# A change to a kernel

A Trainium2 kernel in raw Bass. Each change is traced through the code before it is run; then its result is given, and at the end why.

## The inputs

From the reference program:

~~~python
D_MODEL = 1024
BATCH = 1
SEQ = 512
DEPTH = 2
N_A_LAYERS = DEPTH // 2
N_B_LAYERS = DEPTH - N_A_LAYERS
GDN_HEADS = 8
GDN_DK = 128
GDN_DV = 128
D_QK = GDN_HEADS * GDN_DK
D_VA = GDN_HEADS * GDN_DV
GDN_CONV_CH = 2 * D_QK + D_VA
GDN_IN = 2 * D_QK + 2 * D_VA + 2 * GDN_HEADS
CONV_WIDTH = 4
CHUNK = 64
MLA_HEADS = 8
Q_LORA = 512
KV_LORA = 256
D_NOPE = 128
D_ROPE = 64
D_V = 128
ROPE_THETA = 10000.0
Q_BLOCK = 128
N_EXPERTS = 64
TOP_K = 8
N_GROUPS = 8
TOPK_GROUPS = 4
D_EXPERT = 256
D_SHARED = 256
ROUTED_SCALE = 2.5
EXPERT_BLOCK = 128
DN_ALPHA = (2 * DEPTH) ** 0.25
DN_BETA = (8 * DEPTH) ** -0.25
EPS = 1e-6
LN_EPS = 1e-5
F32 = jnp.float32
kernel_name = 'yoco_gdn_mla_moe_deepnorm'
~~~

The reference program's inputs, by name, type and shape:

~~~text
x: float32 [1, 512, 1024]
a_w_in: float32 [1, 1024, 4112]
a_conv_w: float32 [1, 4, 3072]
a_A_log: float32 [1, 8]
a_dt_bias: float32 [1, 8]
a_onorm_w: float32 [1, 128]
a_w_out: float32 [1, 1024, 1024]
b_w_dq: float32 [1, 1024, 512]
b_qnorm_w: float32 [1, 512]
b_w_uq: float32 [1, 512, 1536]
b_w_o: float32 [1, 1024, 1024]
kv_w_dkv: float32 [1024, 320]
kv_norm_w: float32 [256]
kv_w_ukv: float32 [256, 2048]
ln1_g: float32 [2, 1024]
ln1_b: float32 [2, 1024]
ln2_g: float32 [2, 1024]
ln2_b: float32 [2, 1024]
moe_w_router: float32 [2, 1024, 64]
moe_router_bias: float32 [2, 64]
moe_w_gate: float32 [2, 64, 1024, 256]
moe_w_up: float32 [2, 64, 1024, 256]
moe_w_down: float32 [2, 64, 256, 1024]
moe_ws_gate: float32 [2, 1024, 256]
moe_ws_up: float32 [2, 1024, 256]
moe_ws_down: float32 [2, 256, 1024]
~~~

## The kernel

This version passes the check below. Parts that the changes do not touch are left out, as marked.

~~~python
from contextlib import ExitStack
import numpy as np
import concourse.bass as bass
from concourse import mybir
F32 = mybir.dt.float32
F32R = mybir.dt.float32r
U32 = mybir.dt.uint32
I32 = mybir.dt.int32
ALU = mybir.AluOpType
ACT = mybir.ActivationFunctionType
AX = mybir.AxisListType
P = 128
T = 512
TT = T // P
D = 1024
KD = D // P
H = 8
HG = 4
CONV = 4
N_QKV = 3 * H
# ... lines 21 to 28 left out
GROUPS = 8
# ... lines 30 to 33 left out
SLOTS_IN_RING = 12
# ... lines 35 to 37 left out
UNIT = 2048
# ... lines 39 to 43 left out
CH_GU = 4
# ... lines 45 to 47 left out
EPS = 1e-6
LN_EPS = 1e-5
NEG = -3.0e38
SUB = 32
QUADS = P // SUB
# ... lines 53 to 73 left out
        self.sem, self.base = sem, 0
def build(nc, a, out):
    ctx = ExitStack()
    with ctx:
# ... lines 78 to 85 left out
        bank = [ctx.enter_context(nc.psum_tensor(f"bank{i}", [P, 512], F32)) for i in range(8)]
# ... lines 87 to 90 left out
        ring, ring_r = sb_both("ring", [P, SLOTS_IN_RING, UNIT])
# ... lines 92 to 94 left out
        ident = const[:, C_ID, :]
# ... lines 96 to 99 left out
        def heads(ap):
            return ap.rearrange("p (h q) -> p h q", q=P)
# ... lines 102 to 115 left out
        qkv_ready = sem("qkv_ready")
        qkv_w_hi = sem("qkv_w_hi")
        qkv_w_lo = sem("qkv_w_lo")
# ... lines 119 to 138 left out
        def flat(w):
# ... lines 140 to 207 left out
        def loaded(n):
            slot, turn_no, _ = place[n]
            done = sum(1 for m in in_slot[slot][:turn_no] if not isinstance(m, tuple))
            return slot_loaded[slot].sem, LOADED * (done + 1)
# ... lines 212 to 217 left out
        def load_units(sp, lo, hi):
            for n in range(lo, hi):
                view, width, _, _ = units[n]
                if slot_free(n):
                    used, value = slot_free(n)
                    sp.wait_ge(used.sem, value)
# ... lines 224 to 247 left out
        def act_copy_transposed(act, tt):
            for half in range(2):
                n = 2 * tt + half
                act.wait_ge(tr_ready.sem, tr_ready.base + n + 1)
                nc.scalar.copy(hT[:, half * 4:half * 4 + 4, tt * P:(tt + 1) * P], heads(bank[n % 2][:, :])).then_inc(tr_copied.sem, 1)
# ... lines 253 to 262 left out
        def act_rows(act, tt):
            for half in range(2):
                n = 2 * tt + half
                act.wait_ge(hT_ready.sem, hT_ready.base + n + 1)
                nc.scalar.copy(hT[:, half * 4:half * 4 + 4, tt * P:(tt + 1) * P], heads(bank[6 + half][:, :])).then_inc(hT_copied.sem, 1)
# ... lines 268 to 289 left out
        def dve_layer_norm(v, tt, stats, gain, bias):
# ... lines 291 to 299 left out
            nc.vector.scalar_tensor_tensor(out=r, in0=r, scalar=s[:, 14:15], in1=bias[:, :], op0=ALU.mult, op1=ALU.add).then_inc(ln_done.sem, 1)
# ... lines 301 to 317 left out
        SYSTEMS = TT * H
        BLOCK = SUB * SYSTEMS
# ... lines 320 to 323 left out
        lower = ring[:, 9, 0:BLOCK].rearrange("p (i j) -> p i j", j=SUB)
        solved = ring[:, 9, BLOCK:2 * BLOCK].rearrange("p (i c) -> p i c", c=SUB)
        X_sys, Y_sys = ring[:, 8, 0:BLOCK], ring[:, 9, 0:BLOCK]
        X_packed = ring[:, 8, BLOCK:2 * BLOCK].rearrange("p (c m) -> p c m", m=SYSTEMS)
        Y_packed = ring[:, 9, BLOCK:2 * BLOCK].rearrange("p (i m) -> p i m", m=SYSTEMS)
        sdec = ring[:, 8, 0:H * P].rearrange("p (h q) -> p h q", q=P)
        o_sq8 = ring[:, 9, 0:H * P].rearrange("p (h q) -> p h q", q=P)
        def quad(b):
            return slice(SUB * b, SUB * b + SUB)
        proj = ExitStack()
        w_ab = sb("w_ab", [P, KD, 2 * H], scope=proj)
        conv_rows = sb("conv_rows", [CONV * N_QKV, P], scope=proj)
        conv_w = sb("conv_w", [P, CONV, N_QKV], scope=proj)
# ... lines 337 to 340 left out
        squares = conv_out
        hT_h = sb("hT_h", [P, KD, T], F32R, scope=proj)
        hT_l = sb("hT_l", [P, KD, T], F32R, scope=proj)
        qkv_h = sb("qkv_h", [P, 2, KD // 2, P], F32R, scope=proj)
        qkv_l = sb("qkv_l", [P, 2, KD // 2, P], F32R, scope=proj)
        gate_in = sb("gate_in", [P, TT, H], scope=proj)
        gate_abs = sb("gate_abs", [P, TT, H], scope=proj)
        one_row = sb("one_row", [P, 2 * H - 1 + P], scope=proj)
        sums = sb("sums", [P, T], scope=proj)
        sum_cols = sb("sum_cols", [P, TT, H], scope=proj)
        gcol_neg = sb("gcol_neg", [P, TT, H], scope=proj)
        sq_sys = sb("sq_sys", [P, SUB], scope=proj)
        gain_sys = sb("gain_sys", [P, SUB], scope=proj)
        beta_sys = sb("beta_sys", [P, SUB], scope=proj)
# ... lines 355 to 360 left out
        conv_done = sem("conv_done")
        hT_hi = sem("hT_hi")
        first_half_used = sem("first_half_used")
# ... lines 364 to 366 left out
        sums_ready = sem("sums_ready")
        sums_copied = sem("sums_copied")
        eps_set = sem("eps_set")
        v_copied = sem("v_copied")
        z_done = sem("z_done")
# ... lines 372 to 376 left out
        kq_done = sem("kq_done")
        packed_done = sem("packed_done")
# ... lines 379 to 381 left out
        z_used = sem("z_used")
        SMALL_0 = 16 * 4
        qkv_bank = (bank[4], bank[5], bank[0])
# ... lines 385 to 403 stand in the diff
            return ring[:, slot:slot + 2, k * 256:(k + 1) * 256]
        def z_parts(n):
            return [w[:, n % 2, :, :].rearrange("p a b -> p (a b)") for w in (qkv_h, qkv_l)]
# ... lines 407 to 413 stand in the diff
                unit_wait(act, 12 + 2 * half)
                unit_wait(act, 13 + 2 * half)
            if n < 2:
                used = qkv_ready if n else first_half_used
                act.wait_ge(used.sem, used.base + N_QKV)
            elif (n - 2) % KD == KD - 1:
                act.wait_ge(z_ready.sem, z_ready.base + TT * ((n - 2) // KD + 1))
            else:
                act.wait_ge(z_used.sem, z_used.base + (n - 2) // KD * (KD - 1) + (n - 2) % KD + 1)
            nc.scalar.copy(two_halves(z_parts(n)[0]), z_cols(n)).then_inc(qkv_w_hi.sem, 1)
# ... lines 424 to 429 stand in the diff
            v.wait_ge(qkv_w_hi.sem, qkv_w_hi.base + 2 * N_QKV + n + 1)
            high, low = z_parts(n)
            nc.vector.tensor_tensor(two_halves(low), z_cols(n), two_halves(high).bitcast(F32), ALU.subtract).then_inc(qkv_w_lo.sem, 1)
        def act_open_gate(act, half):
            for tt in range(TT):
                act.wait_ge(z_ready.sem, z_ready.base + TT * half + tt + 1)
                nc.scalar.activation(z_gate[:, tt, half * 512:(half + 1) * 512], z_bank(half, tt)[:, :], ACT.Silu).then_inc(z_done.sem, 1)
        with nc.Block(name="gdn_projections") as block:
# ... lines 438 to 445 left out
            def _(act):
# ... lines 447 to 450 left out
                for n in range(2 * TT):
# ... lines 452 to 454 left out
                    nc.scalar.copy(hT[:, k, tok], heads(bank[n % 2][:, :]))
                    nc.scalar.copy(hT_h[:, k, tok], heads(bank[n % 2][:, :])).then_inc(hT_hi.sem, 1)
                act_qkv_hi(act, 0, range(2))
# ... lines 458 to 466 left out
                def copy_v(h):
                    act.wait_ge(side_ready.sem, side_ready.base + h + 1)
                    nc.scalar.copy(v_tok[:, :, h, :], heads(bank[6 + h % 2][:, :])).then_inc(v_copied.sem, 1)
# ... lines 470 to 480 left out
                def distances(first):
                    if first == 0:
                        act.wait_ge(gate_rows_in.sem, gate_rows_in.base + 16)
                    tt, h0 = divmod(first, H)
                    for h in range(h0, h0 + 4):
                        last = nc.scalar.activation(sym[:, tt, h, :], sym[:, tt, h, :], ACT.Abs, bias=gcol_neg[:, tt, h:h + 1])
                    if first % 16 == 12:
# ... lines 488 to 496 stand in the diff
                    last.then_inc(packed_done.sem, 1)
                def square_pair(n):
                    for c in (2 * n, 2 * n + 1):
                        if c >= 2:
                            act.wait_ge(sums_ready.sem, sums_ready.base + c - 1)
                        else:
# ... lines 503 to 514 stand in the diff
                    dst = qkT[:, c, :] if c < 2 * H else conv_act[:, c % 2, :]
                    nc.scalar.activation(dst, conv_out[:, c % 2, :], ACT.Silu).then_inc(silu_done.sem, 1)
                    if c >= 2 * H + 2:
                        copy_v(c - 2 - 2 * H)
                    if c == 3:
                        gate_rows()
                    elif c == 4:
                        load_gate_rows()
                    elif 6 <= c < 14:
# ... lines 524 to 537 stand in the diff
                    if n == KD - 2:
                        act.wait_ge(norms_ready.sem, norms_ready.base + 1)
                        nc.scalar.activation(k_norm[:, :, :], k_norm[:, :, :], ACT.Sqrt).then_inc(k_root.sem, 1)
                    elif n == KD + 1:
                        act_open_gate(act, 0)
            @block.tensor
            def _(pe):
# ... lines 545 to 547 left out
                nc.tensor.transpose(bank[3][:, 0:CONV * N_QKV], conv_rows[:, :], const[0:CONV * N_QKV, C_ID, 0:CONV * N_QKV]).then_inc(convw_ready.sem, 1)
# ... lines 549 to 554 left out
                def transpose_v(h):
# ... lines 556 to 559 left out
                    for tt in range(TT):
                        last = nc.tensor.transpose(bank[6 + h % 2][:, tt * P:(tt + 1) * P], conv_act[:, c % 2, tt * P:(tt + 1) * P], ident)
# ... lines 562 to 570 left out
                def keys_queries(u):
                    tt, pair = divmod(u, KQ_PAIRS)
                    if u == 0:
                        pe.wait_ge(silu_done.sem, silu_done.base + 2 * H)
                    if u >= 3:
                        pe.wait_ge(kq_done.sem, kq_done.base + u - 2)
                    for j in range(2):
                        h, tok = 2 * pair + j, slice(tt * P, (tt + 1) * P)
                        last = nc.tensor.matmul(kq_bank(u)[:, 2 * j * P:2 * (j + 1) * P], lhsT=qkT[:, H + h, tok], rhs=qk_of[:, :, h, tok], start=True, stop=True)
                    last.then_inc(kq_ready.sem, 1)
                def sum_squares(c):
                    pe.wait_ge(squared.sem, squared.base + c + 1)
                    if c == 0:
                        pe.wait_ge(z_done.sem, z_done.base + 1)
                    nc.tensor.matmul(bank[4][:, :], lhsT=one_row[:, 2 * H - 1 - c:2 * H - 1 - c + P], rhs=squares[:, c % 2, :], start=c == 0, stop=c == H - 1).then_inc(sums_ready.sem, 1)
                def transpose_sums():
                    pe.wait_ge(sums_copied.sem, sums_copied.base + 1)
                    for tt in range(TT):
                        last = nc.tensor.transpose(bank[4][:, tt * P:(tt + 1) * P], sums[:, tt * P:(tt + 1) * P], ident)
                    last.then_inc(sums_ready.sem, 1)
                for c in range(N_QKV):
# ... lines 592 to 621 stand in the diff
                        wh, wl = z_parts(n)
                        nc.tensor.matmul(out, lhsT=hT_l[:, k, tok], rhs=wh, start=k == 0, stop=False)
                        nc.tensor.matmul(out, lhsT=hT_h[:, k, tok], rhs=wl, start=False, stop=False)
                        last = nc.tensor.matmul(out, lhsT=hT_h[:, k, tok], rhs=wh, start=False, stop=k == KD - 1)
                        if k == KD - 1:
                            last.then_inc(z_ready.sem, 1)
                        elif tt == TT - 1:
# ... lines 629 to 635 left out
                    elif n == KD + 6:
                        transpose_sums()
            @block.vector
            def _(v):
                for n in range(2 * TT):
# ... lines 641 to 643 left out
                    nc.vector.tensor_tensor(hT_l[:, k, tok], heads(bank[n % 2][:, :]), hT_h[:, k, tok].bitcast(F32), ALU.subtract).then_inc(tr_copied.sem, 1)
                dve_qkv_lo(v, 0, range(2))
                v.wait_ge(convw_ready.sem, convw_ready.base + 1)
                link(v, "dve", nc.vector.tensor_copy(conv_w[:, :, :], bank[3][:, 0:CONV * N_QKV].rearrange("p (j c) -> p j c", c=N_QKV)))
# ... lines 648 to 650 left out
                nc.vector.tensor_tensor(gate_in[:, :, :], ab[:, :, 0:H], dt_bias[:, :].unsqueeze(1).to_broadcast([P, TT, H]), ALU.add).then_inc(ab_dve.sem, 1)
                link(v, "dve", nc.vector.tensor_single_scalar(beta[:, :, :], beta[:, :, :], 1.0, ALU.add))
                link(v, "dve", nc.vector.reciprocal(beta[:, :, :], beta[:, :, :]))
                v.wait_ge(ab_act.sem, ab_act.base + 3)
                link(v, "dve", nc.vector.scalar_tensor_tensor(out=gate_in[:, :, :], in0=gate_in[:, :, :], scalar=0.0, in1=gate_abs[:, :, :], op0=ALU.max, op1=ALU.add))
                nc.vector.scalar_tensor_tensor(out=g_tok[:, :, :], in0=gate_in[:, :, :], scalar=-1.0, in1=a_log[:, :].unsqueeze(1).to_broadcast([P, TT, H]), op0=ALU.mult, op1=ALU.mult).then_inc(g_ready.sem, 1)
                nc.vector.transpose(beta_sys[:, :], beta[:, :, :].rearrange("p t h -> p (t h)"))
                own = lambda ins: link(v, "dve", ins)
                def decayed(u):
                    tt, pair = divmod(u, KQ_PAIRS)
                    if u % (2 * KQ_PAIRS) == 0:
                        v.wait_ge(sym_done.sem, sym_done.base + u // (2 * KQ_PAIRS) + 1)
                    v.wait_ge(kq_ready.sem, kq_ready.base + u + 1)
                    c0 = tt % 2 * H * P + pair * 2 * P
                    dst = ring[:, 4 + tt // 2:11 + tt // 2:6, c0:c0 + 2 * P].rearrange("p a (h q) -> p a h q", q=P)
                    src = kq_bank(u)[:, :].rearrange("p (h a q) -> p a h q", a=2, q=P)
# ... lines 667 to 673 stand in the diff
                    own(nc.vector.reciprocal(gain_sys[:, :], sq_sys[:, :]))
                    own(nc.vector.tensor_tensor(gain_sys[:, :], gain_sys[:, :], beta_sys[:, :], ALU.mult))
                    own(nc.vector.tensor_tensor(lower, lower, gain_sys[:, :].unsqueeze(2).to_broadcast([P, SUB, SUB]), ALU.mult))
                def eliminate(j):
                    rows, cols = SUB - 1 - j, j + 1
# ... lines 679 to 690 stand in the diff
                def norms():
                    v.wait_ge(sums_ready.sem, sums_ready.base + H + 1)
# ... lines 693 to 702 stand in the diff
                    x, y = qkv_bank[c % 3], conv_out[:, c % 2, :]
                    link(v, "dve", nc.vector.tensor_scalar(y, x[:, :], conv_w[:, CONV - 1, c:c + 1], None, ALU.mult))
                    for back in range(1, CONV):
                        if back == CONV - 1 and c + 2 < N_QKV:
                            dve_qkv_lo(v, c + 2, [0])
                        w = conv_w[:, CONV - 1 - back, c:c + 1]
                        ins = nc.vector.scalar_tensor_tensor(out=y[:, back:T], in0=x[:, 0:T - back], scalar=w, in1=y[:, back:T], op0=ALU.mult, op1=ALU.add)
# ... lines 710 to 737 stand in the diff
                nc.gpsimd.memset(eps_col[:, 0:1], EPS).then_inc(eps_set.sem, 1)
                nc.gpsimd.memset(eps_col[:, 1:2], LN_EPS).then_inc(eps_set.sem, 1)
                nc.gpsimd.memset(one_row[:, :], 0.0).then_inc(eps_set.sem, 1)
                pool.wait_ge(eps_set.sem, eps_set.base + 3)
                nc.gpsimd.memset(one_row[:, 2 * H - 1:2 * H], 1.0).then_inc(eps_set.sem, 1)
                pool.wait_ge(qkv_w_lo.sem, qkv_w_lo.base + 2 * N_QKV)
                nc.gpsimd.memset(ring[:, 9, BLOCK:2 * BLOCK], 0.0).then_inc(z_identity.sem, 1)
                pool.wait_ge(z_identity.sem, z_identity.base + 1)
                nc.gpsimd.memset(ring[:, 9, BLOCK:2 * BLOCK:SUB + 1], 1.0).then_inc(z_identity.sem, 1)
# ... lines 747 to 763 left out
        def dve_rms(v, tt):
            o = v_tok[:, tt, :, :]
            link(v, "dve", nc.vector.tensor_tensor(o, o, o_rms[:, tt, :].unsqueeze(2).to_broadcast([P, H, P]), ALU.mult))
        def dve_gate(v, tt):
            o = v_tok[:, tt, :, :]
            if tt == 0:
                v.wait_ge(z_done.sem, z_done.base + 2 * TT)
            nc.vector.tensor_tensor(o, o, heads(z_gate[:, tt, :]), ALU.mult).then_inc(gated_ready.sem, 1)
# ... lines 772 to 777 left out
        def per_head(ap):
            return ap.unsqueeze(2).to_broadcast([P, HG, P])
        def own_blocks(b):
            return X0[quad(b), :, quad(b)], X_packed, Y0[quad(b), :, quad(b)], Y_packed
        with nc.Block(name="gdn_delta_rule") as block:
# ... lines 783 to 793 left out
            def _(pe):
                def keys_T(tt, g):
                    if tt > 0:
                        pe.wait_ge(state_done.sem, state_done.base + at(tt - 1, g))
                    for h in range(HG):
                        last = nc.tensor.transpose(banks_of(g)[0][:, h * P:(h + 1) * P], qkT[:, H + HG * g + h, tt * P:(tt + 1) * P], ident)
                    last.then_inc(ktok_ready.sem, 1)
# ... lines 801 to 807 left out
                def inverse5(tt, g):
                    pe.wait_ge(p5_copied.sem, p5_copied.base + at(tt, g))
                    pe.wait_ge(ym_done.sem, ym_done.base + tt + 1)
                    if tt == 0 and g == 0:
                        pe.wait_ge(z_done.sem, z_done.base + 2 * TT)
# ... lines 813 to 815 left out
                def transpose_X(tt, g):
                    pe.wait_ge(x_done.sem, x_done.base + at(tt, g))
                    for h in range(HG):
                        last = nc.tensor.transpose(banks_of(g)[1][:, h * P:(h + 1) * P], X[:, HG * g + h, :], ident)
# ... lines 820 to 858 left out
                    for h in range(HG if tt < TT - 1 else 0):
                        last = nc.tensor.matmul(banks_of(g)[0][:, h * P:(h + 1) * P], lhsT=k_dec[:, HG * g + h, :], rhs=v_new[:, HG * g + h, :], start=True, stop=True)
                    last.then_inc(scan_ready.sem, 1)
                for tt in range(-1, TT):
                    ahead = tt + 1 < TT
                    for g in range(2):
                        if tt < 0:
                            keys_T(0, g)
                        elif tt > 0:
                            from_state(tt, g)
                        if ahead:
                            product5(tt + 1, g)
                    for g in range(2):
                        if tt >= 0:
                            from_values(tt, g)
                        if ahead:
                            inverse5(tt + 1, g)
                    for g in range(2) if ahead else ():
                        if tt >= 0:
                            keys_T(tt + 1, g)
# ... lines 879 to 885 left out
            def _(act):
                def systems_x(tt):
                    act.wait_ge(x_done.sem, x_done.base + 2 * tt)
                    for b in range(QUADS):
# ... lines 890 to 893 left out
                def systems_y(tt):
# ... lines 895 to 898 left out
                    for b in range(QUADS):
# ... lines 900 to 906 left out
                for tt in range(-1, TT):
# ... lines 908 to 910 left out
                    for g in range(2) if ahead else ():
                        act.wait_ge(p5_ready.sem, p5_ready.base + at(tt + 1, g))
                        nc.scalar.copy(prod[:, hs(g), :], heads(banks_of(g)[1][:, :])).then_inc(p5_copied.sem, 1)
                    for g in range(2) if tt >= 0 else ():
                        act.wait_ge(scan_ready.sem, scan_ready.base + at(tt, g))
                        nc.scalar.copy(v_tok[:, tt, hs(g), :], heads(banks_of(g)[3][:, :])).then_inc(o_copied.sem, 1)
                    if tt == 0:
                        nc.scalar.activation(q_gain[:, :, :], q_gain2[:, :, :], ACT.Sqrt, scale=float(P))
                    for g in range(2) if ahead else ():
                        act.wait_ge(t_ready.sem, t_ready.base + at(tt + 1, g))
                        nc.scalar.copy(Y[:, hs(g), :], heads(banks_of(g)[1][:, :])).then_inc(t_copied.sem, 1)
                        act.wait_ge(p6_ready.sem, p6_ready.base + at(tt + 1, g))
                        nc.scalar.copy(prod[:, hs(g), :], heads(banks_of(g)[2][:, :])).then_inc(p6_copied.sem, 1)
# ... lines 924 to 926 left out
                    for g in range(2) if ahead else ():
                        act.wait_ge(uw_ready.sem, uw_ready.base + at(tt + 1, g))
                        if tt >= 0:
                            nc.scalar.copy(keg_wT[:, hs(g), :], heads(banks_of(g)[2][:, :]))
                            nc.scalar.copy(v_tok[:, tt + 1, hs(g), :], heads(banks_of(g)[1][:, :])).then_inc(uw_copied.sem, 1)
                        else:
                            nc.scalar.copy(v_new[:, hs(g), :], heads(banks_of(g)[1][:, :])).then_inc(uw_copied.sem, 1)
            @block.vector
            def _(v):
# ... lines 936 to 943 left out
                def scale_keys(tt, g):
                    v.wait_ge(ktok_ready.sem, ktok_ready.base + at(tt, g))
                    ins = nc.vector.tensor_tensor(k_dec[:, hs(g), :], heads(banks_of(g)[0][:, :]), per_head(ecol[:, 1, tt, hs(g)]), ALU.mult)
                    if tt > 0:
                        ins = nc.vector.tensor_tensor(keg_wT[:, hs(g), :], heads(banks_of(g)[0][:, :]), per_head(ecol[:, 0, tt, hs(g)]), ALU.mult)
                    ins.then_inc(k_scaled.sem, 1)
                def new_values(tt, g):
                    v.wait_ge(ws_ready.sem, ws_ready.base + at(tt - 1, g))
                    nc.vector.tensor_tensor(v_new[:, hs(g), :], v_tok[:, tt, hs(g), :], heads(banks_of(g)[0][:, :]), ALU.subtract).then_inc(vnew_done.sem, 1)
                def new_state(tt, g):
                    v.wait_ge(scan_ready.sem, scan_ready.base + at(tt, g))
                    if tt > 0:
                        v.wait_ge(state_decayed.sem, state_decayed.base + at(tt - 1, g))
                        ins = nc.vector.tensor_tensor(state[:, hs(g), :], sdec[:, hs(g), :], heads(banks_of(g)[0][:, :]), ALU.add)
# ... lines 958 to 960 left out
                def new_X(tt, g):
                    v.wait_ge(i5_ready.sem, i5_ready.base + at(tt, g))
                    v.wait_ge(xm_done.sem, xm_done.base + tt + 1)
                    nc.vector.tensor_tensor(X[:, hs(g), :], X0[:, hs(g), :], heads(banks_of(g)[2][:, :]), ALU.subtract).then_inc(x_done.sem, 1)
                def new_Y(tt, g):
                    v.wait_ge(i6_ready.sem, i6_ready.base + at(tt, g))
                    nc.vector.tensor_tensor(Y[:, hs(g), :], Y[:, hs(g), :], heads(banks_of(g)[1][:, :]), ALU.subtract).then_inc(y_done64.sem, 1)
# ... lines 968 to 997 left out
            def _(pool):
# ... lines 999 to 1007 left out
                def decay_state(tt, g):
                    pool.wait_ge(state_done.sem, state_done.base + at(tt - 1, g))
                    nc.gpsimd.tensor_tensor(sdec[:, hs(g), :], state[:, hs(g), :], eg_rows[:, tt - 1, hs(g), P - 1:P].to_broadcast([P, HG, P]), ALU.mult).then_inc(state_decayed.sem, 1)
# ... lines 1011 to 1034 left out
        def mixer_out(name, layer, mix_h, mix_l, w_hi):
# ... lines 1036 to 1042 left out
            def w_cols(n):
                half, k = divmod(n, KD)
                slot = slot_of(u0 + 2 * half)
                return ring[:, slot:slot + 2, k * 256:(k + 1) * 256]
            def w_low(n):
                half, k = divmod(n, KD)
                slot = slot_of(u0 + 2 * half)
# ... lines 1050 to 1060 left out
            def w_lo(v, n):
                v.wait_ge(w_hi_done.sem, w_hi_done.base + n + 1)
                nc.vector.tensor_tensor(w_low(n), w_cols(n), w_high(n).rearrange("p (u c) -> p u c", u=2).bitcast(F32), ALU.subtract).then_inc(w_lo_done.sem, 1)
            with nc.Block(name=name) as block:
                @block.sync
                def _(sp):
                    sp.dma_start(gain[:, :], a["ln1_g"][layer].partition_broadcast(P)).then_inc(small_in.sem, 16)
                    sp.dma_start(bias[:, :], a["ln1_b"][layer].partition_broadcast(P)).then_inc(small_in.sem, 16)
                    sp.dma_start(w_router[layer][:, :], flat(a["moe_w_router"][layer])).then_inc(router_in.sem, 16)
# ... lines 1070 to 1102 left out
                def _(v):
# ... lines 1104 to 1108 left out
                    for tt in range(TT):
                        for half in range(2):
# ... lines 1111 to 1115 left out
                            nc.vector.scalar_tensor_tensor(out=r, in0=r, scalar=ALPHA, in1=bank[4 + n % 2][:, :], op0=ALU.mult, op1=ALU.add).then_inc(mixed_added.sem, 1)
# ... lines 1117 to 1160 left out
        small_in.base = SMALL_0
# ... lines 1162 to 1183 left out
        def act_gated_hi(act, tt):
            if tt == 0:
                act.wait_ge(onorm_in.sem, onorm_in.base + 16)
            for half in range(2):
                n = 2 * tt + half
                act.wait_ge(tr_ready.sem, tr_ready.base + n + 1)
                nc.scalar.activation(gated_h[:, half * 4:half * 4 + 4, tt * P:(tt + 1) * P], heads(bank[n % 2][:, :]), ACT.Copy, scale=onorm[:, 0:1]).then_inc(gated_hi.sem, 1)
        def dve_gated_lo(v, tt):
            for half in range(2):
# ... lines 1193 to 1195 left out
                nc.vector.scalar_tensor_tensor(out=gated_l[:, k, tok], in0=heads(bank[n % 2][:, :]), scalar=onorm[:, 0:1], in1=gated_h[:, k, tok].bitcast(F32), op0=ALU.mult, op1=ALU.subtract).then_inc(tr_copied.sem, 1)
# ... lines 1197 to 1202 left out
        def moe(layer):
# ... lines 1204 to 1289 left out
            def pe_gate_up(pe, r, i, shared=False, halfway=lambda: None):
# ... lines 1291 to 1301 left out
                for k in range(KD):
                    c, part = divmod(k, KD // CH_GU)
# ... lines 1304 to 1373 left out
            def act_rows_T(act, r, i):
                for half in range(2):
# ... lines 1376 to 1378 left out
                    nc.scalar.copy(xgT_h[:, r % 2, 4 * half:4 * half + 4, :], heads(bank[2 + half][:, :])).then_inc(xgT_hi.sem, 1)
# ... lines 1380 to 1387 left out
            def act_down_hi(act, r, i, shared=False):
# ... lines 1389 to 1392 left out
                nc.scalar.copy(down_h[:, :], ring[:, down_slot, 0:CH]).then_inc(down_hi.sem, 1)
# ... lines 1394 to 1406 left out
            def act_last_hm_T(act):
# ... lines 1408 to 1410 left out
                nc.scalar.copy(hmT_f[:, :, :], heads(bank[4][:, 0:2 * P])).then_inc(hmT_copied.sem, 1)
# ... lines 1412 to 1474 left out
            def dve_index(v, done):
                nc.vector.tensor_scalar(index_all[:, :], bank[5][:, T // 2:T // 2 + E], -1.0, float(T), ALU.mult, ALU.add).then_inc(done.sem, 1)
# ... lines 1477 to 1483 left out
            def dve_rows_T(v, r, i):
                for half in range(2):
                    v.wait_ge(xgT_hi.sem, xgT_hi.base + 2 * r + 1 + half + 8 * i)
                    k = slice(4 * half, 4 * half + 4)
                    nc.vector.tensor_tensor(xgT_l[:, r % 2, k, :], heads(bank[2 + half][:, :]), xgT_h[:, r % 2, k, :].bitcast(F32), ALU.subtract).then_inc(xgT_copied.sem, 1)
            def dve_hm_T(v, r, i, shared=False):
                m = r if shared else TT + r
                v.wait_ge(hmT_hi.sem, hmT_hi.base + m + 1 + 4 * i)
                nc.vector.tensor_tensor(hmT_l[:, m % 2, :], bank[4][:, 0:P], hmT_h[:, m % 2, :].bitcast(F32), ALU.subtract).then_inc(hmT_copied.sem, 1)
            def dve_gu_lo(v, r, i, parts):
                gate_slot, _, _ = item_units(r, i, False)
                for c in parts:
                    v.wait_ge(gu_hi.sem, gu_hi.base + CH_GU * r + c + 1 + 4 * CH_GU * i)
                    nc.vector.tensor_tensor(gu_l[:, c, :, :], gate_up_cols(gate_slot, c * CH // 2, CH // 2), gu_h[:, c, :, :].bitcast(F32), ALU.subtract).then_inc(gu_lo.sem, 1)
            def dve_down_lo(v, r, i, shared=False):
# ... lines 1499 to 1501 left out
                nc.vector.tensor_tensor(down_l[:, :], ring[:, down_slot, 0:CH], down_h[:, :].bitcast(F32), ALU.subtract).then_inc(down_lo.sem, 1)
            def dve_sum(v, tt):
# ... lines 1504 to 1506 left out
                for half in range(2):
                    c = slice(half * 512, half * 512 + 512)
                    ins = nc.vector.scalar_tensor_tensor(out=y[tt % 2][:, c], in0=resid[:, tt, c], scalar=ALPHA, in1=down_bank(tt, half)[:, :], op0=ALU.mult, op1=ALU.add)
# ... lines 1510 to 1529 left out
            def dve_route(v, while_tokens_turn):
# ... lines 1531 to 1550 left out
                own = group_score[:, :, :].unsqueeze(3).to_broadcast([P, TT, GROUPS, GROUPS])
                low = const[:, C_LOW, 0:GROUPS * GROUPS].unsqueeze(1).to_broadcast([P, TT, GROUPS * GROUPS])
# ... lines 1553 to 1571 left out
                tt_(token_at[:, :, :, :], picked[:, :, :].rearrange("p (h j) e -> p j h e", h=2), const[:, C_TOK, 0:TT].rearrange("p (h j) -> p j h", h=2).unsqueeze(3).to_broadcast([P, 2, 2, E]), ALU.mult).then_inc(token_done.sem, 1)
# ... lines 1573 to 1667 left out
            def dve_over(v):
                steps_done = [0]
                def own(ins):
                    steps_done[0] += 1
                    ins.then_inc(ov["own"].sem, 1)
                    v.wait_ge(ov["own"].sem, ov["own"].base + steps_done[0])
# ... lines 1674 to 1751 left out
            def act_sum_of(act, tt):
                s, spent = stats[:, tt, :], xg[tt % 2][:, 0:D]
# ... lines 1754 to 1757 left out
            def act_spread_of(act, tt):
                s, spent = stats[:, tt, :], xg[tt % 2][:, 0:D]
# ... lines 1760 to 1786 left out
            with nc.Block(name=f"moe{layer}") as block:
                @block.sync
                def _(sp):
# ... lines 1790 to 1795 left out
                    def load_unit(r, i, j):
                        n = U + 3 * r + j
                        if slot_free(n):
                            used, value = slot_free(n)
# ... lines 1800 to 1901 left out
                def _(v):
                    dve_route(v, lambda: dve_product(v, 0, 0, True))
                    own = lambda ins: link(v, "dve", ins)
# ... lines 1905 to 2340 left out
~~~

## The check

Each version is built for the chip and then run in the instruction-level simulator with its race detector on. The run must end, and the outputs must be finite and agree with the reference within bounds. A version can fail by a data race, a semaphore race, a deadlock, NaN or inf, wrong values, a read of memory that it has not written, or a refusal by the build. The simulator fills memory that was never written with NaN and refuses most reads of bytes that still belong to an earlier tile. The race detector takes semaphore waits and drains, with what follows from them, as order. Queue order serves between TensorE's matmuls and transposes, except in the row-tile case below; on another engine it does not order a compute instruction's write after an earlier compute instruction's read, whatever the distance. It also counts as data races, when nothing orders them, two engines on one PSUM bank and 32-partition quadrant, reads included; two matmuls from different row tiles of one tiling mode into one bank and quadrant; and two Pool instructions in which different Q7 cores both read or both write the same 16 partitions, the cores being counted from each operand's start partition. A wait on an engine's compute instruction covers its earlier compute instructions. Most reads of SBUF or PSUM bytes last written under another tensor's name are refused, padding included.

## Change 1, to the kernel above

~~~diff
--- before.py
+++ after.py
@@ -385,19 +385,24 @@
         def qkv_cols(c, part):
             u, half = divmod(c, 2)
             return unit_cols(u)[:, 4 * part:4 * part + 4, half * P:(half + 1) * P]
+        TWO_DEEP = 2 * H + 1
+        second_h, second_l = (ring_r[:, 10, BLOCK * j:BLOCK * j + BLOCK].rearrange("p (a k q) -> p a k q", a=2, q=P) for j in range(2))
+        def split_of(c):
+            return (second_h, second_l) if c < TWO_DEEP and c % 2 else (qkv_h[:, :, :, :], qkv_l[:, :, :, :])
         def act_qkv_hi(act, c, parts):
             for part in parts:
                 if c % 2 == 0 and part == 0:
                     unit_wait(act, c // 2)
-                if c >= 1 and part == 0:
-                    act.wait_ge(first_half_used.sem, first_half_used.base + c)
-                elif c >= 1:
-                    act.wait_ge(qkv_ready.sem, qkv_ready.base + c)
-                nc.scalar.copy(qkv_h[:, part, :, :], qkv_cols(c, part)).then_inc(qkv_w_hi.sem, 1)
+                used = c - 1 if c < TWO_DEEP else c
+                if used >= 1 and part == 0:
+                    act.wait_ge(first_half_used.sem, first_half_used.base + used)
+                elif used >= 1:
+                    act.wait_ge(qkv_ready.sem, qkv_ready.base + used)
+                nc.scalar.copy(split_of(c)[0][:, part, :, :], qkv_cols(c, part)).then_inc(qkv_w_hi.sem, 1)
         def dve_qkv_lo(v, c, parts):
             for part in parts:
                 v.wait_ge(qkv_w_hi.sem, qkv_w_hi.base + 2 * c + part + 1)
-                nc.vector.tensor_tensor(qkv_l[:, part, :, :], qkv_cols(c, part), qkv_h[:, part, :, :].bitcast(F32), ALU.subtract).then_inc(qkv_w_lo.sem, 1)
+                nc.vector.tensor_tensor(split_of(c)[1][:, part, :, :], qkv_cols(c, part), split_of(c)[0][:, part, :, :].bitcast(F32), ALU.subtract).then_inc(qkv_w_lo.sem, 1)
         def z_cols(n):
             half, k = divmod(n, KD)
             slot = slot_of(12 + 2 * half)
@@ -407,7 +412,7 @@
         def two_halves(ap):
             return ap.rearrange("p (u b) -> p u b", u=2)
         def z_bank(half, tt):
-            return bank[(4, 5, 0, 1, 3, 7, 2, 6)[TT * half + tt]]
+            return bank[(4, 5, 1, 0, 3, 7, 2, 6)[TT * half + tt]]
         def act_z_hi(act, n):
             half, k = divmod(n, KD)
             if k == 0:
@@ -424,6 +429,9 @@
         KQ_PAIRS = H // 2
         KQ_UNITS = TT * KQ_PAIRS
         qk_of = qkT[:, :, :].rearrange("p (a h) t -> p a h t", a=2)
+        def kq_units(c):
+            first = 3 * (c - 1 - 2 * H)
+            return range(min(first, KQ_UNITS), min(first + 3, KQ_UNITS))
         def kq_bank(u):
             return bank[1 + u % 3]
         def dve_z_lo(v, n):
@@ -488,9 +496,10 @@
                         link(act, "act", last)
                 def decays(half):
                     nc.scalar.activation(sym[:, 2 * half:2 * half + 2, :, :], sym[:, 2 * half:2 * half + 2, :, :], ACT.Exp, scale=-1.0).then_inc(sym_done.sem, 1)
-                def pack(half):
+                def pack(half, part):
                     act.wait_ge(kq_done.sem, kq_done.base + 2 * KQ_PAIRS * (half + 1))
-                    for b in range(QUADS):
+                    act.wait_ge(qkv_w_lo.sem, qkv_w_lo.base + 2 * (N_QKV - 2))
+                    for b in (2 * part, 2 * part + 1):
                         dst = packed[quad(b), :, 2 * H * half:2 * H * (half + 1)]
                         src = ring[quad(b), 10 + half, :].rearrange("p (m q) -> p q m", q=P)[:, quad(b), :]
                         last = nc.scalar.copy(dst, src)
@@ -503,12 +512,16 @@
                             act.wait_ge(silu_done.sem, silu_done.base + N_QKV - 1 + c)
                         nc.scalar.activation(squares[:, c % 2, :], qkT[:, c, :], ACT.Square).then_inc(squared.sem, 1)
                 act.wait_ge(eps_set.sem, eps_set.base + 2)
-                act_qkv_hi(act, 1, [0])
+                act_qkv_hi(act, 1, range(2))
                 for c in range(N_QKV):
-                    if c + 1 < N_QKV:
+                    if TWO_DEEP <= c + 1 < N_QKV:
                         act_qkv_hi(act, c + 1, [1])
                     if c + 2 < N_QKV:
-                        act_qkv_hi(act, c + 2, [0])
+                        act_qkv_hi(act, c + 2, range(2) if c + 2 < TWO_DEEP else [0])
+                    elif c + 2 == N_QKV:
+                        act_z_hi(act, 0)
+                    else:
+                        act_z_hi(act, 1)
                     act.wait_ge(conv_done.sem, conv_done.base + c + 1)
                     if c >= 2 * H + 2:
                         act.wait_ge(side_ready.sem, side_ready.base + c - 2 * H - 1)
@@ -524,14 +537,15 @@
                         distances(4 * (c - 6))
                         if c in (9, 13):
                             decays((c - 9) // 4)
-                    elif c == N_QKV - 2:
-                        pack(0)
-                act_z_hi(act, 0)
+                    elif c in (N_QKV - 4, N_QKV - 3):
+                        pack(0, c - N_QKV + 4)
+                    elif c == N_QKV - 1:
+                        pack(1, 0)
+                        pack(1, 1)
                 copy_v(H - 2)
-                act_z_hi(act, 1)
-                pack(1)
+                act_z_hi(act, 2)
                 copy_v(H - 1)
-                for n in range(2, 2 * KD):
+                for n in range(3, 2 * KD):
                     if n >= KD + 4:
                         square_pair(n - KD - 4)
                     act_z_hi(act, n)
@@ -592,30 +606,29 @@
                     if c >= 3:
                         pe.wait_ge(conv_done.sem, conv_done.base + c - 2)
                     out = qkv_bank[c % 3][:, :]
+                    high, low = split_of(c)
                     for part in range(2):
                         pe.wait_ge(qkv_w_lo.sem, qkv_w_lo.base + 2 * c + part + 1)
                         for j in range(4):
                             k = 4 * part + j
-                            nc.tensor.matmul(out, lhsT=qkv_l[:, part, j, :], rhs=hT_h[:, k, :], start=k == 0, stop=False)
-                            nc.tensor.matmul(out, lhsT=qkv_h[:, part, j, :], rhs=hT_l[:, k, :], start=False, stop=False)
-                            last = nc.tensor.matmul(out, lhsT=qkv_h[:, part, j, :], rhs=hT_h[:, k, :], start=False, stop=k == KD - 1)
+                            nc.tensor.matmul(out, lhsT=low[:, part, j, :], rhs=hT_h[:, k, :], start=k == 0, stop=False)
+                            nc.tensor.matmul(out, lhsT=high[:, part, j, :], rhs=hT_l[:, k, :], start=False, stop=False)
+                            last = nc.tensor.matmul(out, lhsT=high[:, part, j, :], rhs=hT_h[:, k, :], start=False, stop=k == KD - 1)
                         last.then_inc(qkv_ready.sem if part else first_half_used.sem, 1)
                     if c == 2:
                         gate_sums()
                     if c > 2 * H:
                         transpose_v(c - 1 - 2 * H)
-                        keys_queries(2 * (c - 1 - 2 * H))
-                        keys_queries(2 * (c - 1 - 2 * H) + 1)
-                for u in range(2 * H - 2, KQ_UNITS):
-                    keys_queries(u)
+                        for u in kq_units(c):
+                            keys_queries(u)
                 for n in range(2 * KD):
                     half, k = divmod(n, KD)
                     pe.wait_ge(qkv_w_lo.sem, qkv_w_lo.base + 2 * N_QKV + n + 1)
                     for tt in range(TT):
                         if k == 0 and half == 0 and tt == 0:
-                            pe.wait_ge(conv_done.sem, conv_done.base + N_QKV)
-                        elif k == 0 and half == 0 and tt == TT - 1:
                             pe.wait_ge(kq_done.sem, kq_done.base + KQ_UNITS)
+                        elif k == 0 and half == 0 and tt % 2:
+                            pe.wait_ge(conv_done.sem, conv_done.base + N_QKV - 1 + tt // 2)
                         elif k == 0 and half == 1 and tt == 0:
                             pe.wait_ge(v_copied.sem, v_copied.base + H)
                         out, tok = z_bank(half, tt)[:, :], slice(tt * P, (tt + 1) * P)
@@ -667,7 +680,7 @@
                     by = sym[:, tt, 2 * pair:2 * pair + 2, :].unsqueeze(1).to_broadcast([P, 2, 2, P])
                     nc.vector.tensor_tensor(dst, src, by, ALU.mult).then_inc(kq_done.sem, 1)
                 def systems():
-                    v.wait_ge(packed_done.sem, packed_done.base + 2)
+                    v.wait_ge(packed_done.sem, packed_done.base + 4)
                     own(nc.vector.transpose(ring[:, 9, 0:BLOCK], ring[:, 8, 0:BLOCK]))
                     own(nc.vector.tensor_single_scalar(sq_sys[:, :], ring[:, 9, 0:BLOCK:SUB + 1], EPS, ALU.add))
                     nc.vector.transpose(k_norm[:, :, :].rearrange("p t h -> p (t h)"), sq_sys[:, :]).then_inc(norms_ready.sem, 1)
@@ -679,12 +692,9 @@
                     part = outer[:, 0:rows * cols].rearrange("p (i c) -> p i c", c=cols)
                     own(nc.vector.tensor_tensor(part, lower[:, j + 1:, j:j + 1].to_broadcast([P, rows, cols]), solved[:, j:j + 1, 0:cols].to_broadcast([P, rows, cols]), ALU.mult))
                     own(nc.vector.tensor_tensor(solved[:, j + 1:, 0:cols], solved[:, j + 1:, 0:cols], part, ALU.subtract))
-                def inverses():
-                    by = gain_sys[:, :].unsqueeze(1).to_broadcast([P, SUB, SUB])
-                    own(nc.vector.tensor_tensor(X_sys.rearrange("p (c i) -> p i c", i=SUB), solved, by, ALU.mult))
-                    own(nc.vector.tensor_tensor(Y_sys.rearrange("p (i c) -> p i c", c=SUB), solved, by, ALU.mult))
-                    nc.vector.transpose(ring[:, 8, BLOCK:2 * BLOCK], X_sys)
-                    nc.vector.transpose(ring[:, 9, BLOCK:2 * BLOCK], Y_sys)
+                def inverse(scaled, flat, slot):
+                    own(nc.vector.tensor_tensor(scaled, solved, gain_sys[:, :].unsqueeze(1).to_broadcast([P, SUB, SUB]), ALU.mult))
+                    nc.vector.transpose(ring[:, slot, BLOCK:2 * BLOCK], flat)
                 def copy_sums():
                     v.wait_ge(sums_ready.sem, sums_ready.base + H)
                     nc.vector.tensor_copy(sums[:, :], bank[4][:, :]).then_inc(sums_copied.sem, 1)
@@ -693,10 +703,12 @@
                     own(nc.vector.tensor_scalar(sum_cols[:, :, :], heads(bank[4][:, :])[:, :, 0:H], 1.0, EPS, ALU.mult, ALU.add))
                     own(nc.vector.reciprocal(q_gain2[:, :, :], sum_cols[:, :, :]))
                     nc.vector.tensor_single_scalar(q_gain2[:, :, :], q_gain2[:, :, :], 1.0 / (P * P), ALU.mult)
-                dve_qkv_lo(v, 1, [0])
+                dve_qkv_lo(v, 1, range(2))
                 for c in range(N_QKV):
-                    if c + 1 < N_QKV:
+                    if TWO_DEEP <= c + 1 < N_QKV:
                         dve_qkv_lo(v, c + 1, [1])
+                    elif c + 1 == N_QKV:
+                        dve_z_lo(v, 0)
                     v.wait_ge(qkv_ready.sem, qkv_ready.base + c + 1)
                     if c >= 2:
                         v.wait_ge(silu_done.sem, silu_done.base + c - 1)
@@ -710,28 +722,29 @@
                         if back < CONV - 1:
                             link(v, "dve", ins)
                     ins.then_inc(conv_done.sem, 1)
+                    if c + 2 < TWO_DEEP:
+                        dve_qkv_lo(v, c + 2, [1])
                     if c > 2 * H:
-                        decayed(2 * (c - 1 - 2 * H))
-                        decayed(2 * (c - 1 - 2 * H) + 1)
-                dve_z_lo(v, 0)
-                for u in range(2 * H - 2, KQ_UNITS):
-                    decayed(u)
+                        for u in kq_units(c):
+                            decayed(u)
                 dve_z_lo(v, 1)
+                dve_z_lo(v, 2)
                 v.wait_ge(z_identity.sem, z_identity.base + 2)
                 systems()
-                low, spent = 2, 1.8
+                low, spent = 3, 1.8
                 for j in range(SUB - 1):
-                    while low < KD + 6 and spent >= 1.8:
+                    if spent >= 1.8:
                         dve_z_lo(v, low)
                         low, spent = low + 1, spent - 1.8
                     eliminate(j)
                     spent += 0.4 + 0.00208 * (SUB - 1 - j) * (j + 1)
-                for n in range(low, KD + 6):
+                inverse(X_sys.rearrange("p (c i) -> p i c", i=SUB), X_sys, 8)
+                dve_z_lo(v, low)
+                inverse(Y_sys.rearrange("p (i c) -> p i c", c=SUB), Y_sys, 9)
+                for n in range(low + 1, 2 * KD):
                     dve_z_lo(v, n)
-                copy_sums()
-                dve_z_lo(v, KD + 6)
-                dve_z_lo(v, KD + 7)
-                inverses()
+                    if n == KD + 6:
+                        copy_sums()
                 norms()
             @block.gpsimd
             def _(pool):
~~~

### Trace

1. The hunks, in order.
- `TWO_DEEP = 17` and `split_of(c)` put odd c below 17 in `ring_r[:, 10, ...]` (two views of 1024) and leave the rest in `qkv_h`/`qkv_l`. The ACT waits are relaxed to `used = c - 1`.
- `z_bank` swaps banks 0 and 1 for tt 2 and 3.
- `kq_units(c)` gives three units per c.
- `pack(half, part)` does two quads per call and adds a wait `qkv_w_lo >= 44`.
- The ACT loop issues both parts two chunks ahead, `act_z_hi(0)` and `(1)` at c = 22 and 23, the packs at c = 20, 21 and 23, then `act_z_hi(2)`.
- The PE takes `high, low`, `kq_units`, and new waits for z at n = 0.
- On DVE, `systems` waits for `packed_done` 4 and `inverses` is split into `inverse`. The lo schedule changes, the z_lo interleave starts at 3 with no upper cap, and `copy_sums` moves into the last loop.

2. Shape and life of the second buffer. BLOCK is 32*32 = 1024 = 2*4*128, so the two views fill slot 10's 2048 columns. The last odd chunk there is c = 15. The first other writer printed is `decayed(0)`, on DVE at c = 17, after `qkv_ready` 18, so the PE has finished c = 15. `decayed` of tt 0 and 1 rewrites all 2048 columns through `ring` before `pack` reads them. Which load units sit in slot 10 early is in left-out lines. The dtype and engines match the old `qkv_h`/`qkv_l` uses.

3. Can ACT overwrite a half still being read? At c = 0 it issues hi(2), with `used` = 1: part 0 waits `first_half_used` 1 and part 1 waits `qkv_ready` 1. The PE waited for `qkv_w_lo` first, so DVE's read of `qkv_h` is covered too. At c = 14, hi(16) waits for 15, the end of chunk 14. At c = 15, hi(17, part 0) goes to `qkv_h` with `used` = 17, the first half of chunk 16, the last user. The order is kept.

4. Counting. ACT hi runs 0, 1, 2..16 in pairs, then 17/0, 17/1, 18/0, up to 23/1 at c = 22, z 0 at c = 22, z 1 at c = 23. DVE lo runs in the same order: c = 14 ends with 16/1, c = 15 gives 17/0, c = 16 starts with 17/1, c = 22 starts with 23/1, c = 23 starts with z 0. The indices `2*c+part+1` and `48+n+1` hold.

5. Keys and queries: c = 17 gives units 0..2, c = 18 gives 3..5, c = 21 gives 12..14, c = 22 gives 15, c = 23 none. The last unit at c waits for `kq_done` 3*(c-17), which DVE supplied at c-1. Up to c = 21, DVE's conv at c needs the first half of PE chunk c+1, which follows those units, so no cycle arises there. Banks 1 to 3 are each reused only after `kq_done`.

6. `pack(0, 0)` at c = 20 needs `kq_done` 8 (DVE at c = 19) and `qkv_w_lo` 44 (lo(21, part 1), at the start of DVE c = 20, whose hi was issued at the start of ACT c = 20). Both arrive. Four increments of `packed_done` meet the wait for 4.

7. Banks of z at n = 0: tt 0 is bank 4 (conv of c = 21), covered by `kq_done` 16, which DVE issues after conv 22. tt 1 is bank 5 with `conv_done` 23. tt 2 is bank 1, last used by unit 15 and covered by the same `kq_done`. tt 3 is bank 0 with `conv_done` 24. As the Trainium skill's PSUM page states, two engines on one bank and quadrant collide; each of these has a wait that closes it.

8. `inverse`: X's product is linked by `own` before its transpose into slot 8. Y's product overwrites `lower`, whose readers were linked, and `solved` is overwritten only after Y's linked read. Sound.

9. The elimination loop: does `low` stay in range with the cap `low < KD + 6` gone? It starts at 3 with `spent` 1.8. At j = 0 the test passes: `dve_z_lo(3)`, `low` 4, `spent` 0, then 0.4 + 0.00208*31*1 = 0.464 is added. Each step adds at most 0.4 + 0.00208*256 = 0.93, so one call per trip suffices and remainders carry over.

The count of calls by the start of j = 30 is 1 + floor(S/1.8), where S is the sum over j = 0..29. The sum of (31-j)(j+1) over j = 0..30 is 32*496 - 10416 = 5456; without j = 30 it is 5425. S = 30*0.4 + 0.00208*5425 = 12 + 11.28 = 23.28. 23.28/1.8 = 12.9, so 12 more calls: 13 in all, n = 3..15. The loop ends with `low` = 16. The margin is wide: the twelfth later call needs 21.6.

10. What follows with `low` = 16? After the X inverse comes `dve_z_lo(v, low)`, that is n = 16, waiting `qkv_w_hi.base + 2 * N_QKV + n + 1` = 48 + 17 = 65. ACT issues 48 qkv copies and z copies n = 0, 1, 2 and `range(3, 2 * KD)`, up to 15: 64 increments. 65 is never reached within this block.

Then `range(low + 1, 2 * KD)` is `range(17, 16)`, empty, so `if n == KD + 6: copy_sums()` is never issued either. The PE, at n = 14, executes `transpose_sums()`, which waits for `sums_copied` 1 and stops for ever.

11. Could the in-loop calls stop earlier? z_lo(14) needs z_hi(14), with `z_used` 7+4+1 = 12, the end of PE n = 12. z_lo(15) needs squares 6 and 7, which wait for `sums_ready` 5 and 6. Formerly `copy_sums` with its wait for 8 preceded z_lo(14), so the PE issues all eight sums before n = 14. Both calls get through; DVE reaches n = 16.

12. Is the bad call a build refusal instead? `z_cols(16)` takes half 2 and `slot_of(16)`, k = 0, columns 0..256. `slot_of` is left out; later units exist in the ring's list, so a valid view is likely.

13. Weighing: the buffers, banks and counts trace as ordered. The interleave overruns by Python arithmetic fixed at build time, so on every schedule DVE waits for a 65th increment that is never made, and the PE waits for sums that are never copied. A hang is forecast.

Verdict before the run: it deadlocks (chance of passing: 4 in 100).

### Result

The version deadlocked.

~~~text
DeadlockException: Deadlock detected!
simulate(): machine quiescent with 43 timeline(s) still parked — deadlock:
  core 0 I-1484: parked on SemWait { wait: SyncWait { sync_type: semaphore, id: 156, ant_name: Some("sums_copied"), wait_mode: sem_ge_imm, wait_value: Some(1), wait_reg: None }, receive_overhead_ns: 29 }
  core 0 I-2051: parked on SemWait { wait: SyncWait { sync_type: semaphore, id: 114, ant_name: Some("qkv_w_hi"), wait_mode: sem_ge_imm, wait_value: Some(65), wait_reg: None }, receive_ove
~~~

## Trying a fix

Steps 9 and 10 found it: thirteen interleaved calls leave `low` at 16. `dve_z_lo(v, low)` is the message's `qkv_w_hi` wait for 65, against 64 increments, and `copy_sums` is never reached, hence I-1484's `sums_copied` wait. The cap must leave `low` at 13 or less.

~~~diff
--- before.py
+++ after.py
@@ -734,5 +734,5 @@
                 low, spent = 3, 1.8
                 for j in range(SUB - 1):
-                    if spent >= 1.8:
+                    if low < KD + 5 and spent >= 1.8:
                         dve_z_lo(v, low)
                         low, spent = low + 1, spent - 1.8
~~~

Ten loop calls cover n = 3..12, then 13 falls between the inverses, and the last loop issues 14, `copy_sums` and 15. The old cap KD + 6 would leave `low` at 14 and still skip `copy_sums`. z_lo(14) needs only `z_used` 12, and the eight sums precede PE n = 14, so no cycle appears. What remains is a race or wrong value hidden behind the hang, likely small since DVE got through the elimination. Chance of passing: 85 in 100.

The patched version passed the check.

The pass bears out the counts: with the cap at `KD + 5`, `low` ends at 13, each remaining `dve_z_lo` has its increment, and `copy_sums()` is issued. The patch cures the fault and gives up interleaving n = 13..15 with the elimination. The forecast's "needs only `z_used` 12" is false: ACT's `square_pair(2)` comes first and waits for `sums_ready` 3 and 4. The calls of `sum_squares` stand in left-out lines; that all eight precede n = 14 is inferred from the kernel before the change, which passed. The patched version was not run on a chip.

## Why change 1 failed

The rule comes from the code: every wait needs enough increments, and n must stay below `2 * KD`. Before the change, the cap `low < KD + 6` kept the interleave at or below n = 13, and `copy_sums()` stood outside any loop, so no value of `low` could skip it.

A chip would hang too: the Trainium skill's page on hangs names unsatisfiable semaphore waits.

The trace in hindsight. Steps 9 and 10 decided it, and their counts hold. Step 5 is false in "the last unit at c waits for `kq_done` 3*(c-17)" at c = 22: unit 15 waits for 13, not 15; no conclusion changes. Step 12's open doubt is settled: the build accepted the n = 16 call, and the run reached its wait. Step 11 inferred from the old place of `copy_sums` that the PE issues all eight sums before n = 14; the failing run did get past n = 15. Step 2 left slot 10's early loads to left-out lines. The first run reported only the deadlock and never reached the Y half of step 8. The patched version ran through it and passed with the buffers, banks and packs of steps 2 to 8 in place, though no run tested those hunks one by one.

To carry over. When a greedy interleave loop loses its upper cap, run its counter to the end and check that every index-driven wait after it has an increment. Check also that a call tied to one index inside a trailing `range` is still reached.
